# A change to a kernel

A Trainium2 kernel in raw Bass. Each change is traced through the code before it is run; then its result is given, and at the end why.

## The inputs

From the reference program:

~~~python
D_MODEL = 1024
BATCH = 1
SEQ = 256
DEPTH = 2
D_POOL = D_MODEL // 2
POOL_WINDOWS = (2, 4, 8, 16)
N_POOL_GROUPS = len(POOL_WINDOWS)
POOL_GROUP = D_POOL // N_POOL_GROUPS
D_ATTN = D_MODEL // 2
HEAD_DIM = 64
N_HEADS = D_ATTN // HEAD_DIM
DILATED_PATTERNS = ((128, 1), (512, 4), (2048, 16))
Q_BLOCK = 128
D_IN = D_POOL + 3 * D_ATTN
D_FF = 2816
N_EXPERTS = 8
TOP_K = 2
D_FF_EXPERT = 3584
EPS = 1e-6
N_DENSE = (DEPTH + 1) // 2
N_MOE = DEPTH // 2
D_MIX = D_MODEL
N_HEADS_A = 4
N_HEADS_B = 4
N_HEADS_C = D_MIX // HEAD_DIM - N_HEADS_A - N_HEADS_B
ROPE_DIM = HEAD_DIM // 4
ROPE_THETA = 500000.0
MOBA_BLOCK = 256
MOBA_TOPK = 3
DSA_TOPK = 256
IDX_HEADS = 8
IDX_DIM = 64
N_MOD = 9
RMS_EPS = 1e-6
NEG = -1e30
D_IN_2 = sum(SPLIT_SIZES)
_drawn_inputs = setup_inputs
def setup_inputs(seed=0):
    out = dict(first_inputs(seed))
    for name, value in second_inputs(seed + 1).items():
        if name != "x":
            out[name + "_2"] = value
    return out
def setup_inputs(seed=0):
    import zlib
    import numpy as np
    out = dict(_drawn_inputs(seed))
    spreads = {}
    factors = {'b_ada_2': 2.671, 'norm_g_2': 2.771, 'qk_g_2': 8.0, 'out_g_2': 4.263}
    for name, (base, spread) in spreads.items():
        noise = np.random.default_rng([zlib.crc32(name.encode()), seed]).standard_normal(out[name].shape)
        drawn = base * np.exp(spread * noise) if base else spread * noise
        out[name] = __import__('jax').numpy.asarray(drawn.astype(out[name].dtype))
    for name, factor in factors.items():
        out[name] = (out[name] * factor).astype(out[name].dtype)
    return out
~~~

## The kernel

This version passes the check below. Parts that the changes do not touch are left out, as marked.

~~~python
from contextlib import ExitStack
import concourse.bass as bass
import numpy as np
from concourse import mybir
P = 128
T = 256
D = 1024
KB = D // P
TT = T // P
D_FF = 2816
D_FFX = 3584
NE = 8
# ... lines 13 to 17 left out
HD = 64
N_MOD = 9
EPS = 1e-6
NEG = -1e30
# ... lines 22 to 32 left out
IN_COLS = IN1_V, IN2_V
QKV_DST = (4, 5, 8, 9, None, None, None, None, 6, 7, 10, 11)
# ... lines 35 to 41 stand in the diff
ADA_PER = 2 * MODB // 4
ADA_SLOTS = 4
ADA_FFN = (0, 2, 3, 4)
MOD_BATCH = {5: 1, 6: 2, 7: 2, 8: 3, 9: 4, 10: 4}
STREAM = [IN1, OUTP, FF, IN1, OUTP, NE * FX] + [FF, IN2, OUTP, FF] * 2
STARTS = [sum(STREAM[:i]) for i in range(len(STREAM) + 1)]
N_TILES = STARTS[-1]
IN_STAGE = (0, 3, 7, 11)
# ... lines 50 to 52 left out
HEAD_AT = {n: i for i, n in enumerate(HEADS)}
SECOND_AT = {n: i for i, n in enumerate(n for n in HEADS if HEADS[n] in FFN_STAGE)}
CAT_FIRST = 4
# ... lines 56 to 59 left out
SPLITS = [STARTS[i] - (STREAM[MOE_STAGE] if i > MOE_STAGE else 0) for i in range(len(STREAM) + 1)]
SPLIT_INPUTS = ["n0", "c0", "n1", "n2", "c1", "n5", "n6", "c2", "n7", "n8", "n9", "c3", "n10"]
# ... lines 62 to 70 stand in the diff
N_CONST = _at
VEC = {}
_at = 0
for _n, _w in (("norm_mix", 2 * KB), ("norm_ffn", 2 * KB), ("final", KB), ("cat_g", 2 * KB),
               ("norm_g", 6 * KB), ("out_g", 2 * KB), ("qk_g", 8), ("b_ada", 2 * MODB), ("eps", 1)):
    VEC[_n] = (_at, _w)
    _at += _w
N_VEC = _at
EPS_AT = VEC["eps"][0]
def build(nc, x_in, wstream, astream, crow, wpool, wrouter, vectors, consts, out):
    fp32 = mybir.dt.float32
# ... lines 82 to 86 left out
    with ctx:
        def sb(name, shape, dtype=fp32):
            return ctx.enter_context(nc.sbuf_tensor(name, shape, dtype))
        def sem(name):
            return ctx.enter_context(nc.semaphore(name))
# ... lines 92 to 95 left out
        hT = sb("hT", [P, KB, T])
# ... lines 97 to 99 left out
        sq = sb("sq", [P, KB, T])
        proj = sb("proj", [P, 21, T])
# ... lines 102 to 113 left out
        o_sq = sq[:, 0:2, :], proj[:, 6:8, :]
# ... lines 115 to 117 left out
        st_d = branch[:, 0:4 * 2 * (T + P)].rearrange("p (b i t) -> p b i t", b=4, i=2)
        st_a = [sm[:, :, :].rearrange("p k t -> p (k t)")[:, i * (T + P):(i + 1) * (T + P)] for i in range(2)]
        st_a += [spare[:, a:a + T + P] for a in (T + P, 4 * T)]
        norm_s = pT[:, 0:2, :, :].rearrange("p a k t -> p a (k t)")
# ... lines 122 to 130 left out
        zeros = branch[:, 0:D]
# ... lines 132 to 148 left out
        both = sb("both", [P, 3 * KB + 1])
# ... lines 150 to 152 left out
        vec = sb("vec", [P, N_VEC])
        wp = proj[:, 16:20, :].rearrange("p (g h) (i f) -> p (g h i) f", g=4, i=2)
        wr = sb("wr", [P, KB, NE])
        def C(name):
            a, w = CONST[name]
            return cst[:, a:a + w]
        def V(name, i=0, n=None):
            a, w = VEC[name]
            return vec[:, a + i:a + i + (n or 1)]
        ps = ctx.enter_context(nc.psum_tensor("ps", [P, 8, 512], fp32))
        Y = ps[:, 0:4, :].rearrange("p b (h t) -> p (b h) t", h=2)
        SS = ps[:, 6, :]
# ... lines 165 to 219 left out
        css_ready = sem("css_ready")
        o_squares = sem("o_squares")
        co_squares = sem("co_squares")
        cat_root = sem("cat_root")
        cat_ready = sem("cat_ready")
# ... lines 225 to 277 left out
        qsq_ready = sem("qsq_ready")
        qss_ready = sem("qss_ready")
# ... lines 280 to 286 stand in the diff
        ir_ready = sem("ir_ready")
        ir_used = sem("ir_used")
        zt_ready = sem("zt_ready")
        l_ready = sem("l_ready")
        sp_ready = sem("sp_ready")
        spm_ready = sem("spm_ready")
# ... lines 293 to 299 stand in the diff
        counts = {"dve": 0, "act": 0, "pool": 0}
        def after(engine, name, instruction):
# ... lines 302 to 366 left out
            return (2, 4)[h] if h < 2 else (1, 0, 2)[(h - 2) % 3]
        def after_bank(h):
# ... lines 369 to 376 stand in the diff
            if HEADS[n] in FFN_STAGE:
                return slice(half * D, (half + 1) * D)
# ... lines 379 to 382 left out
        def head_half(n, k):
            if HEADS[n] not in FFN_STAGE and n:
                return {0: 0, UP // COLS: 1}.get(k)
            return {0: 0, KB // 2: 1}.get(k)
        Y_COUNT = {}
        done = 0
        for stage in Y_STAGE:
# ... lines 390 to 398 left out
        def _(sp):
# ... lines 400 to 413 left out
            sp.dma_start(vec[:, :], vectors).then_inc(x_loaded, 16)
# ... lines 415 to 417 left out
            for dst, src in ((cst[:, :], consts), (wp[:, :, :], wpool), (wr[:, :, :], wrouter)):
                sp.dma_start(dst, src).then_inc(consts_loaded, 16)
# ... lines 420 to 436 left out
        def _(pool):
# ... lines 438 to 462 left out
            def windows(m):
# ... lines 464 to 467 left out
                for i, step in enumerate((1, 2, 4, 8)):
                    dst = win[i % 2]
# ... lines 470 to 472 left out
                    after(pool, "pool", nc.gpsimd.tensor_scalar(
                        sq[:, i, 16:T], dst[:, i, 32:16 + T], 0.5 / step, None, ALU.mult))
                    after(pool, "pool", nc.gpsimd.tensor_tensor(
                        sq[:, i, 0:16], dst[:, i, 16:32], C("invcnt")[:, i * 16:(i + 1) * 16], ALU.mult))
                    src = dst
                nc.gpsimd.tensor_tensor(sq[:, 0:4, :], sq[:, 0:4, :], upad[:, :, 16:16 + T],
                                        ALU.subtract).then_inc(d_ready, 1)
            def ropes(m):
                n = len(PAIRS) * (m - 2)
                for i, (b, w) in enumerate(PAIRS):
                    pool.wait_ge(rot_ready, n + i + 1)
                    nc.gpsimd.tensor_tensor(proj[:, b:b + w, :], proj[:, b:b + w, :],
                                            C("cos").unsqueeze(1).broadcast_to([P, w, T]), ALU.mult)\
# ... lines 486 to 501 stand in the diff
                for e in range(1, NE):
                    pool.dma_start(slot_rows[e * CAP:(e + 1) * CAP, :], zeros[0:CAP, :]).then_inc(zero_rows, 16)
                pool.dma_start(slot_out[(NE - 1) * CAP:NE * CAP, :], zeros[0:CAP, :]).then_inc(zero_rows, 16)
# ... lines 505 to 507 left out
            def token_rows():
# ... lines 509 to 518 left out
                for tt in range(TT):
                    for j in range(2):
                        nc.gpsimd.indirect_dma_start(
                            ytok[:, tt, j, :], None, slot_out[:, :],
                            bass.IndirectOffsetOnAxis(ap=slot_of[:, j, tt:tt + 1], axis=0)).then_inc(rows_back, 16)
# ... lines 524 to 558 left out
        def _(act):
# ... lines 560 to 572 left out
            def inverse_root(dst, log, squares, eps, scale=1.0):
                after(act, "act", nc.scalar.activation(log, squares, ACT.Ln, scale=scale, bias=eps))
                return nc.scalar.activation(dst, log, ACT.Exp, scale=-0.5)
            def norm(n):
# ... lines 577 to 584 left out
                for k in range(KB):
                    if n:
                        act.wait_ge(x_ready, KB * (n - 1 - (n == 5)) + k + 1)
                    nc.scalar.activation(sq[:, k, :], xT[:, k, :], ACT.Square,
                                         scale=both[:, KB + k:KB + k + 1] if n == 5 else D ** -0.5)\
# ... lines 590 to 597 left out
                inverse_root(norm_s[:, 1, :], norm_s[:, 0, :], SS[:, 0:T],
                             both[:, 3 * KB:3 * KB + 1] if n == 5 else V("eps")).then_inc(norm_root, 1)
# ... lines 600 to 610 left out
                elif n >= 5:
                    for k in range(KB):
# ... lines 613 to 619 left out
                        if n == 5:
                            nc.scalar.activation(hT[:, k, :], xT[:, k, :], ACT.Square).then_inc(final_sq, 1)
# ... lines 622 to 633 left out
            def split_input(name, src, ready, before):
                for k in range(KB):
                    act.wait_ge(ready, before + k + 1)
# ... lines 637 to 653 left out
            def hi_outproj(stage):
                for i in range(2, OUTP):
                    hi_tile(stage, i)
            def in_copies(m, first=0, end=None):
                stage = IN_STAGE[m]
                for n, (i, kind, at, last) in list(enumerate(UNITS[m // 2]))[first:end]:
# ... lines 660 to 666 left out
                    else:
                        if m < 2 and 4 <= at < 8:
                            dst, scale = upad[:, at - 4, 16:16 + T], 1.0
                        else:
                            isq = at in (0, 1, 8, 9) if m < 2 else (13 <= F_ORDER[at] < 17)
                            dst = proj[:, QKV_DST[at] if m < 2 else F_ORDER[at], :]
                            scale = HD ** -0.5 if isq else 1.0
                        nc.scalar.activation(dst, ps[:, bank, 0:T], ACT.Copy, scale=scale).then_inc(in_copied, 1)
                    if last:
                        if i + 2 < STREAM[stage]:
# ... lines 677 to 688 stand in the diff
                    act.wait_ge(il_ready, at + 1)
                    if at >= 8:
# ... lines 691 to 700 left out
            def copy_out(u, b):
                tt = u % 2
# ... lines 703 to 709 stand in the diff
            def copy_turned(u):
                act.wait_ge(pt_ready, u + 1)
                if u >= 8:
                    tt = u % 2
                    act.wait_ge(o_ready, u)
                    dst = pT[:, :, 0:tt + 1, :]
                    src = ps[:, 6:8, :].rearrange("p b (h k t) -> p (b h) k t", h=2, k=TT)[:, :, 0:tt + 1, :]
                elif u % 2 == 0:
                    dst = pT[:, :, u % 4 // 2, :]
                    src = ps[:, 2:4, :].rearrange("p b (h k t) -> p (b h) k t", h=2, k=TT)[:, :, 0, :]
                else:
                    dst = proj[:, 0:4, :].rearrange("p (a b) t -> p a b t", a=2) if u % 4 == 1 else \
                        proj[:, 4:12, :].rearrange("p (a b) t -> p a b t", a=2)[:, :, 0:2, :]
                    src = ps[:, 2:4, :].rearrange("p a (b t) -> p a b t", b=2)
                nc.scalar.activation(dst, src, ACT.Copy).then_inc(pt_copied, 1)
            def pair_squares(m, b):
                act.wait_ge(o_copied, 4 * m + b - 2)
                nc.scalar.activation(proj[:, 12:14, :] if b == 4 else sq[:, 0:2, :], cat[:, b:b + 2, :],
                                     ACT.Square).then_inc(csq_ready, 1)
            def pooled(m):
# ... lines 730 to 733 left out
                                         ACT.Copy).then_inc(z_copied, 1)
                act.wait_ge(z_copied, 2 * (m + 1))
# ... lines 736 to 755 stand in the diff
                    nc.scalar.activation(a_hi[:, k, :], cat[:, k, :], ACT.Copy).then_inc(ah_ready, 1)
            def cat_norm(m):
                second_root(m)
                cat_hi(m, range(CAT_FIRST, KB))
                hi_outproj(IN_STAGE[m] + 1)
            def mixer1(m):
                u, out = 4 * m, IN_STAGE[m] + 1
# ... lines 763 to 794 left out
            def log_term(m, h):
                n = 8 * (m - 2) + h
                act.wait_ge(zt_ready, n + 1)
                if n >= 4:
                    act.wait_ge(sp_ready, n - 3)
                z = ps[:, stick_bank(h), 0:T + P]
                term = st_l[n % 4]
                after(act, "act", nc.scalar.activation(term, z, ACT.Abs))
                after(act, "act", nc.scalar.activation(term, term, ACT.Exp, scale=-1.0))
                nc.scalar.activation(term, term, ACT.Ln, bias=1.0).then_inc(l_ready, 1)
            def stick_exp(m, h):
                g = 8 * (m - 2) + h
                act.wait_ge(arg_ready, g + 1)
                if g >= 4:
                    act.wait_ge(co_ready, g - 3)
                nc.scalar.activation(st_a[g % 4], st_d[:, g % 4, 1, :], ACT.Exp, scale=-1.0).then_inc(a_exp, 1)
# ... lines 811 to 817 stand in the diff
                in_copies(m, 0, 9)
                relus(m, range(4))
# ... lines 820 to 842 left out
                exps(u + 3)
                hi_half(out, 0, 1)
# ... lines 845 to 863 stand in the diff
                log_term(m, 7)
# ... lines 865 to 867 left out
                copy_sticks(m, 1)
# ... lines 869 to 878 stand in the diff
                def chunk(c, r=0, last=False):
# ... lines 880 to 1031 left out
        def _(dve):
# ... lines 1033 to 1040 left out
            def norm(n):
# ... lines 1042 to 1060 left out
                def scaled(k):
                    if n < 4:
                        g = V("norm_ffn" if n % 2 else "norm_mix", (n // 2) * KB + k)
                        nc.vector.scalar_tensor_tensor(hT[:, k, :], xT[:, k, :], g, norm_s[:, 1, :],
                                                       ALU.mult, ALU.mult).then_inc(h_ready, 1)
                    else:
                        by = both[:, 2 * KB + k:2 * KB + k + 1] if n == 5 else gs[:, n - 5, k:k + 1]
                        nc.vector.scalar_tensor_tensor(sq[:, k, :], xT[:, k, :], by, norm_s[:, 1, :],
                                                       ALU.mult, ALU.mult).then_inc(normed, 1)
                def rest(k):
                    dve.wait_ge(ah_ready, KB * e + k + 1)
                    if n >= 5:
                        dve.wait_ge(normed, KB * (n - 5) + k + 1)
                        at = s_at(k)
                        nc.vector.scalar_tensor_tensor(
                            a_lo[:, k, :], sq[:, k, :], mod[:, (n - 5) // 3, at:at + 1], a_hi[:, k, :],
                            ALU.add, ALU.subtract).then_inc(as_ready, 1)
# ... lines 1078 to 1110 left out
            def lo_tiles(stage, tiles):
                for i in tiles:
                    for h in range(2):
                        lo(stage, i, *tile_half(stage, i, h), 2 * (SPLITS[stage] + i) + h, h == 1)
# ... lines 1115 to 1140 left out
            def divided(u):
                nk, buf, at = P * (u % 2 + 1), sm2[u % 2], 16 * (u % 2)
                dve.wait_ge(exp_ready, 4 * (u + 1))
                after(dve, "dve", nc.vector.reciprocal(small[:, at + 8:at + 12], small[:, at + 4:at + 8]))
                nc.vector.tensor_tensor(buf[:, :, 0:nk], buf[:, :, 0:nk],
                                        small[:, at + 8:at + 12].unsqueeze(2).broadcast_to([P, 4, nk]), ALU.mult)\
                    .then_inc(p_ready, 1)
            def cat_scaled(m, p):
                k = p
                if m < 2:
# ... lines 1151 to 1158 stand in the diff
                k = p
                dve.wait_ge(ah_ready, KB * SPLIT_INPUTS.index(f"c{m}") + p + 1)
                dve.wait_ge(cat_ready, KB * m + p + 1)
                nc.vector.tensor_tensor(a_lo[:, k, :], cat[:, k, :], a_hi[:, k, :],
                                        ALU.subtract).then_inc(as_ready, 1)
            def cat_norm(m):
                first = CAT_FIRST
                if m < 2:
                    dve.wait_ge(cat_root, 2 * m + 2)
                cat_scaled(m, first)
                for p in range(first + 1, KB):
                    cat_scaled(m, p)
                    cat_rest(m, p - 1)
                cat_rest(m, KB - 1)
                lo_tiles(IN_STAGE[m] + 1, range(2, OUTP))
            def lo_outproj(m, j, h):
                stage = IN_STAGE[m] + 1
                lo(stage, j, h * TILE // 2, (h + 1) * TILE // 2, 2 * (SPLITS[stage] + j) + h, h == 1)
            def mixer1(m):
# ... lines 1178 to 1192 left out
                dve.wait_ge(cat_root, 2 * m + 1)
                for p in range(first):
                    cat_scaled(m, p)
                lo_outproj(m, 0, 1)
                divided(u + 3)
                for p in range(first):
                    cat_rest(m, p)
                for h in range(2):
                    lo_outproj(m, 1, h)
                cat_norm(m)
            def mixer2(m):
                l = m - 2
# ... lines 1205 to 1215 stand in the diff
                    dve.wait_ge(rot_ready, n + 1)
                    if n >= 2:
                        dve.wait_ge(rope_ready, n - 1)
                    term = rope_t[:, i % 2, 0:w, :]
                    after(dve, "dve", nc.vector.tensor_tensor(
                        term, ps[:, 7 - i % 2, 0:w * T].rearrange("p (b t) -> p b t", t=T),
                        C("sin").unsqueeze(1).broadcast_to([P, w, T]), ALU.mult))
                    dve.wait_ge(cos_ready, n + 1)
                    nc.vector.tensor_tensor(proj[:, b:b + w, :], proj[:, b:b + w, :], term, ALU.add)\
                        .then_inc(rope_ready, 1)
                def indexed(i):
# ... lines 1227 to 1234 left out
                    nc.vector.scalar_tensor_tensor(select[tt][:, 0:nk], relu_l[:, i % 8, 0:nk],
                                                   vtok[:, tt, i % 8:i % 8 + 1], so_far,
                                                   ALU.mult, ALU.add).then_inc(ir_used, 1)
# ... lines 1238 to 1242 left out
                def allowed(tt):
# ... lines 1244 to 1246 left out
                    after(dve, "dve", nc.vector.scalar_tensor_tensor(sc, sc, NEG, C(f"cmask{tt}"),
                                                                     ALU.add, ALU.add))
                def softplus(h):
                    n = 8 * l + h
                    dve.wait_ge(l_ready, n + 1)
                    if n >= 4:
                        dve.wait_ge(a_exp, n - 3)
                    z = ps[:, stick_bank(h), 0:T + P]
                    after(dve, "dve", nc.vector.scalar_tensor_tensor(
                        st_d[:, n % 4, 0, :], z, 0.0, st_l[n % 4], ALU.max, ALU.add))
                    nc.vector.tensor_tensor(st_d[:, n % 4, 1, :], st_d[:, n % 4, 0, :], z,
                                            ALU.subtract).then_inc(sp_ready, 1)
# ... lines 1259 to 1268 stand in the diff
                roped(1)
                roped(2)
                lo_tiles(stage, [4])
# ... lines 1272 to 1276 left out
                lo_tiles(stage, [5])
# ... lines 1278 to 1309 left out
                lo_outproj(m, 0, 0)
                divided(u + 3)
                lo_outproj(m, 0, 1)
# ... lines 1313 to 1317 left out
                exponent(4)
                cat_scaled(m, 0)
# ... lines 1320 to 1337 stand in the diff
                def ada_block(i, n_in, at):
                    dve.wait_ge(ada_in[i % ADA_SLOTS], n_in + 16 * (i // ADA_SLOTS + 1))
                    w = ada_w[:, i % ADA_SLOTS, :]
                    nc.vector.scalar_tensor_tensor(w, w, 1.0, silu_row, ALU.mult, ALU.mult,
                                                   accum_out=at).then_inc(ada_used, 1)
                def chunk(c, r=0, last=False, blocks=()):
# ... lines 1344 to 1372 left out
                    nc.vector.tensor_tensor(hid[:, b, :], sg[:, b, :], hid[:, b, :], ALU.mult).then_inc(hid_raw, 1)
# ... lines 1374 to 1402 left out
            def final_scaled(i):
                if i == 1:
                    dve.wait_ge(final_root, 1)
                if 1 <= i <= KB // 2:
                    for k in (2 * i - 2, 2 * i - 1):
                        nc.vector.scalar_tensor_tensor(xT[:, k, :], xT[:, k, :], V("final", k), norm_s[:, 0, :],
                                                       ALU.mult, ALU.mult).then_inc(x_ready, 1)
# ... lines 1410 to 1421 left out
            def moe_wide():
# ... lines 1423 to 1426 left out
                with nc.vector.Fori(0, NE) as e:
                    nc.vector.tensor_tensor(
                        diag.rearrange("p (t c) -> p t c", t=TT),
                        C("ident").unsqueeze(1).broadcast_to([P, TT, P]),
                        rt[:, 3, :, bass.ds(e, 1)].broadcast_to([P, TT, P]), ALU.mult).then_inc(diag_wide, 1)
# ... lines 1432 to 1447 left out
                    for b in range(4):
# ... lines 1449 to 1451 left out
                        nc.vector.tensor_tensor(x2, x2, ps[:, b, :].rearrange("p (h t) -> p h t", h=2),
                                                ALU.add).then_inc(y_added, 1)
# ... lines 1454 to 1461 left out
            def moe_fast():
# ... lines 1463 to 1466 left out
                def spot(e, tt):
                    nc.vector.tensor_scalar(gplace[:, tt, 0:CAP], C("slots"), rt[:, 1, tt, e:e + 1],
                                            rt[:, 3, tt, e:e + 1], ALU.is_equal, ALU.mult).then_inc(gplace_ready, 1)
                def mix(tt, j):
                    if j == 0:
                        dve.wait_ge(rows_back, 16 * 4)
                        nc.vector.tensor_scalar(ytok[:, tt, 0, :], ytok[:, tt, 0, :], rt[:, 9, tt, 0:1], None,
                                                ALU.mult).then_inc(scaled_row, 1)
                    else:
                        dve.wait_ge(scaled_row, tt + 1)
                        nc.vector.scalar_tensor_tensor(ytok[:, tt, 0, :], ytok[:, tt, 1, :], rt[:, 10, tt, 0:1],
                                                       ytok[:, tt, 0, :], ALU.mult, ALU.add).then_inc(mixed_ready, 1)
                def add(i, half, bank):
# ... lines 1480 to 1482 left out
                    nc.vector.tensor_tensor(x4, x4, ps[:, bank:bank + 2, :].rearrange("p b (h t) -> p (b h) t", h=2),
                                            ALU.add).then_inc(ys_added, 1)
                def expert(n_e, r, last=False):
                    for c in range(FX):
# ... lines 1487 to 1489 left out
                        nc.vector.tensor_tensor(hid[0:CAP, n % 2, 0:P], sg[0:CAP, n % 2, 0:P], ps[0:CAP, 4 + n % 2, P:2 * P],
                                                ALU.mult).then_inc(xmul_ready, 1)
# ... lines 1492 to 1537 left out
            def router():
# ... lines 1539 to 1562 left out
                nc.vector.tensor_tensor(lg, oh1, oh2, ALU.add).then_inc(mask_ready, 1)
# ... lines 1564 to 1603 left out
            def modulation(g):
# ... lines 1605 to 1608 left out
                for n in ((0,), (1, 2), (3,), (4, 5))[g]:
                    l, j = divmod(n, 3)
                    scale = mod[:, l, (3 * j + 1) * KB:(3 * j + 2) * KB]
                    nc.vector.scalar_tensor_tensor(gs[:, n, :], scale, 1.0, V("norm_g", n * KB, KB),
                                                   ALU.add, ALU.mult).then_inc(mod_step, 1)
                    nc.vector.tensor_scalar(hg[:, n, :], mod[:, l, (3 * j + 2) * KB:(3 * j + 3) * KB],
                                            1.0 if j == 1 else 0.5, None, ALU.mult).then_inc(mod_step, 1)
# ... lines 1616 to 1648 left out
        def _(pe):
            mm = nc.tensor.matmul
# ... lines 1651 to 1754 left out
            def between_units(m, n):
                l, u, before = m - 2, 4 * m, UNITS_BEFORE[m]
# ... lines 1757 to 1763 stand in the diff
                    if b < KB:
                        pe.wait_ge(qk_ready, 8 * l + b + w)
                    else:
                        pe.wait_ge(in_copied, before + b - 8 + w)
                    if i >= 2:
# ... lines 1769 to 1782 stand in the diff
                    r = (j % 2) * HD
                    if i == 0:
# ... lines 1785 to 1787 left out
                    mm(ps[:, index_bank(i), 0:P * (tt + 1)], proj[r:r + HD, 8 + j // 2, tt * P:(tt + 1) * P],
                       proj[r:r + HD, 12, 0:P * (tt + 1)], start=True, stop=True).then_inc(il_ready, 1)
                if n == 20:
                    pe.wait_ge(qk_ready, 8 * (l + 1))
# ... lines 1792 to 1805 left out
                    values(u + 1, 1, IDX)
                    turned(u + 2, 0)
# ... lines 1808 to 1816 stand in the diff
                    k = p
                    wait_input(f"c{m}", p)
                    pe.wait_ge(split_ready, 2 * (SPLITS[stage] + i) + k // (KB // 2) + 1)
                    for b in range(i * FB, i * FB + FB):
                        at = k * COLS + (b - i * FB) * P
                        ins = mm3(Y[:, b, :], parts(stage, i, at, at + P),
                                  (a_hi[:, k, :], a_lo[:, k, :]), p == 0 and b % 2 == 0, p == KB - 1)
                        if p == KB - 1:
                            ins.then_inc(split_used if Y_COUNT[stage, b][0] else y_done, 1)
                if m < 2:
# ... lines 1827 to 1834 left out
                    blocks(0, 0)
                    blocks(0, 1)
                    values(u + 3, 1, 256)
                    sums(m, 2)
                    blocks(0, 2)
                    blocks(0, 3)
                    sums(m, 3)
                    for p in range(CAT_FIRST):
                        blocks(1, p)
# ... lines 1844 to 1858 stand in the diff
                        blocks(i, p)
                if m >= 2:
# ... lines 1861 to 1906 left out
            def sums(m, part):
                pe.wait_ge(csq_ready, 3 * m + max(part, 1))
                if part < 2:
                    ins = column_sums(SS[:, 0:T], sq[:, 2 * part:2 * part + 2, :], part == 0, part == 1)
                else:
                    ins = column_sums(ps[:, 7, 0:T], proj[:, 12:14, :] if part == 2 else sq[:, 0:2, :],
                                      part == 2, part == 3)
                if part % 2:
                    ins.then_inc(css_ready, 1)
            def column_sums(o, squares, start=True, stop=True):
# ... lines 1917 to 1949 stand in the diff
                if h < 4:
                    pe.wait_ge(in_copied, UNITS_BEFORE[m] + (25, 25, 26, 27)[h])
                else:
                    pe.wait_ge(sp_ready, 8 * l + h - 2)
                if h == 1:
                    pe.wait_ge(s_used, 4 * m + 4)
                z = ps[:, stick_bank(h), :]
                mm(z[:, 0:T], proj[r:r + HD, 17 + b, 0:P], proj[r:r + HD, 13 + b, :],
                   start=True, stop=True)
                mm(z[:, T:T + P], proj[r:r + HD, 17 + b, P:T], proj[r:r + HD, 13 + b, P:T],
                   start=True, stop=True).then_inc(zt_ready, 1)
            def tails(m, h):
                nn = 8 * (m - 2) + h
                if h == 0:
                    pe.wait_ge(s_used, 4 * m + 4)
                elif h == 1:
                    pe.wait_ge(pt_copied, 4 * m + 4)
                else:
                    pe.wait_ge(arg_ready, nn - 1)
                pe.wait_ge(spm_ready, nn + 1)
                a = ps[:, after_bank(h), :]
                spm = st_d[:, nn % 4, 0, :]
                mm(a[:, 0:T], C("after"), spm[:, 0:T], start=True, stop=False)
                mm(a[:, P:T], ones[:, :], spm[:, T:T + P], start=False, stop=True)
                mm(a[:, T:T + P], C("after"), spm[:, T:T + P], start=True, stop=True).then_inc(af_ready, 1)
            def weigh(m, h):
# ... lines 1976 to 1982 stand in the diff
                    pe.wait_ge(o_copied, 4 * m + 4)
                if h % 2 == 0 and b >= 2:
                    pe.wait_ge(co_copied, 4 * l + b - 1)
                o = ps[r:r + HD, weigh_bank(b), :]
                v0 = IDX + 512 + h * HD
                mm(o[:, 0:T], vtok[:, 0, v0:v0 + HD], st_a[nn % 4][:, 0:T], start=True, stop=False)
                mm(o[:, P:T], vtok[:, 1, v0:v0 + HD], st_a[nn % 4][:, T:T + P], start=False,
                   stop=True).then_inc(co_ready, 1)
# ... lines 1991 to 2021 stand in the diff
                base, stage = chunks_before(f), FFN_STAGE[f]
# ... lines 2023 to 2070 left out
            def router():
# ... lines 2072 to 2097 left out
                mm(ps[:, 7, 2 * NE:3 * NE], ones[:, :], m1, start=False, stop=True).then_inc(pos_ready, 1)
# ... lines 2099 to 2147 left out
            def moe_fast():
                def turn(n, r):
                    pe.wait_ge(xmul_ready, r * FX + (n + 3))
                    pe.wait_ge(xhid_lo, r * FX + (n + 2))
                    nc.tensor.transpose(ps[:, 6, 0:CAP], hid[0:CAP, n % 2, 0:P], C("ident")[0:CAP, 0:CAP]).then_inc(xturn_ready, 1)
# ... lines 2153 to 2271 left out
def _value_tiles(w):
    n = w.shape[1] // 256
    t = w.reshape(KB, P, n, 256).transpose(2, 1, 0, 3).reshape(n, P, 2 * D)
    return np.concatenate([t, np.zeros((n, P, TILE - 2 * D), np.float32)], axis=2)
def _ffn_tiles(wg, wu, wd):
    n = wg.shape[1] // P
    gu = np.stack([w.reshape(KB, P, n, P).transpose(2, 1, 0, 3) for w in (wg, wu)], axis=3)
    return np.concatenate([gu.reshape(n, P, 2 * D), wd.reshape(n, P, D)], axis=2)
def _col(v):
    return np.asarray(v).reshape(-1, P).T
def _constants():
    c = np.zeros((P, N_CONST), np.float32)
    def put(name, a):
        at, w = CONST[name]
        c[:, at:at + w] = a.reshape(P, w)
# ... lines 2287 to 2299 stand in the diff
            rot[h + a + 8, h + a] = -1.0
            rot[h + a, h + a + 8] = 1.0
    put("rot", rot)
    put("after", (i[:, None] > i[None, :]).astype(np.float32))
    for tt in range(TT):
        q = tt * P + i[:, None]
        k = np.arange(P * (tt + 1))[None, :]
        d = q - k
        put(f"cmask{tt}", np.where(d >= 0, 0.0, NEG))
# ... lines 2309 to 2316 stand in the diff
    for h in range(0, P, HD):
        for a in range(16):
            cos[h + a], sin[h + a] = np.cos(ang[:, a % 8]), np.sin(ang[:, a % 8])
    put("cos", cos)
    put("sin", sin)
    put("invcnt", np.broadcast_to(np.concatenate([1.0 / np.minimum(t[:16] + 1, w) for w in (2, 4, 8, 16)]),
                                  (P, 4 * 16)))
    put("iota", np.broadcast_to(np.arange(NE), (P, NE)))
    put("slots", np.broadcast_to(np.arange(CAP), (P, CAP)))
    return c
def kernel(**inputs):
# ... lines 2328 to 2332 left out
    def add(tiles):
# ... lines 2334 to 2346 left out
    for l in range(2):
# ... lines 2348 to 2350 left out
        blocks = np.split(np.concatenate([qa, ka, qb, kb, qi, ki, ki, qc, kc], axis=1), len(F_ORDER), axis=1)
        blocks = [blocks[b] for b in F_ORDER]
# ... lines 2353 to 2385 left out
~~~

## The check

Each version is built for the chip and then run in the instruction-level simulator with its race detector on. The run must end, and the outputs must be finite and agree with the reference within bounds. A version can fail by a data race, a semaphore race, a deadlock, NaN or inf, wrong values, a read of memory that it has not written, or a refusal by the build. The simulator fills memory that was never written with NaN and refuses most reads of bytes that still belong to an earlier tile.

## Change 1, to the kernel above

~~~diff
--- before.py
+++ after.py
@@ -35,7 +35,6 @@
 F_ORDER = (8, 9, 10, 11, 12, 0, 1, 2, 3, 4, 5, 6, 7, 13, 17, 14, 18, 15, 19, 16, 20)
 INDEX_JOBS = {8: range(4), 9: range(4, 8), 10: range(8, 12), 11: range(12, 16)}
 ROPE_JOBS = {4: (0,), 5: (1,), 6: (2,), 17: (3,), 18: (4,), 19: (5,), 20: (6,)}
-SPREAD_JOBS = {16: (0, 1), 17: (2, 3)}
 OUTP = -(-KB // FB)
 FF = D_FF // P
 FX = D_FFX // P
@@ -62,9 +61,9 @@
 Y_STAGE = (1, 2, 4, 5, 6, 8, 9, 10, 12, 13)
 CONST = {}
 _at = 0
-for _n, _w in (("ident", P), ("headsel", KB * 16), ("spread", KB * P), ("rot", P), ("after", P),
+for _n, _w in (("ident", P), ("headmean", P), ("rot", P), ("after", P),
                ("cmask0", P), ("cmask1", T),
-               ("lmult0", P), ("lmult1", T), ("strict", T + P), ("cos", T), ("sin", T),
+               ("lmult0", P), ("lmult1", T), ("strict", T + P), ("barred", T + P), ("cos", T), ("sin", T),
                ("invcnt", 4 * 16), ("iota", NE), ("slots", CAP)):
     CONST[_n] = (_at, _w)
     _at += _w
@@ -280,7 +279,8 @@
         qk_ready = sem("qk_ready")
         rot_ready = sem("rot_ready")
         root_ready = sem("root_ready")
-        spread_ready = sem("spread_ready")
+        o_sums = sem("o_sums")
+        o_rooted = sem("o_rooted")
         cos_ready = sem("cos_ready")
         rope_ready = sem("rope_ready")
         il_ready = sem("il_ready")
@@ -293,7 +293,7 @@
         af_ready = sem("af_ready")
         arg_ready = sem("arg_ready")
         a_exp = sem("a_exp")
-        a_ready = sem("a_ready")
+        barred_ready = sem("barred_ready")
         co_ready = sem("co_ready")
         co_copied = sem("co_copied")
         chain = {e: sem(f"chain_{e}") for e in ("dve", "act", "pool")}
@@ -369,8 +369,8 @@
             return (5, 7)[h % 2]
         def weigh_bank(pair):
             return (4, 3)[pair % 2]
-        def cat_bank(p):
-            return (6, 6, 5, 6)[p // 2]
+        def o_root_of(j):
+            return o_sq[j] if j < 2 else sq[:, j + 2:j + 3, :]
         def index_bank(i):
             return 4 + i % 4
         def head_part(n, half):
@@ -486,16 +486,12 @@
                         .then_inc(cos_ready, 1)
             def sticks(m):
                 n = 8 * (m - 2)
-                for h in range(10):
-                    if h < 8:
-                        pool.wait_ge(sp_ready, n + h + 1)
-                        nc.gpsimd.tensor_tensor(st_d[:, h % 4, 0, :], st_d[:, h % 4, 0, :],
-                                                C("strict"), ALU.mult).then_inc(spm_ready, 1)
-                    if h > 1:
-                        g = h - 2
-                        pool.wait_ge(a_exp, n + g + 1)
-                        nc.gpsimd.tensor_tensor(st_a[g % 4], st_a[g % 4],
-                                                C("strict"), ALU.mult).then_inc(a_ready, 1)
+                for h in range(8):
+                    pool.wait_ge(sp_ready, n + h + 1)
+                    nc.gpsimd.tensor_tensor(st_d[:, h % 4, 0, :], st_d[:, h % 4, 0, :],
+                                            C("strict"), ALU.mult).then_inc(spm_ready, 1)
+                    nc.gpsimd.tensor_tensor(st_d[:, h % 4, 1, :], st_d[:, h % 4, 1, :],
+                                            C("barred"), ALU.add).then_inc(barred_ready, 1)
             def zero_slots():
                 nc.gpsimd.memset(zeros, 0.0).then_inc(zero_set, 1)
                 pool.wait_ge(zero_set, 1)
@@ -677,12 +673,14 @@
                             hi_tile(stage, i + 2)
             def key_squares(m):
                 act.wait_ge(in_copied, UNITS_BEFORE[m] + 15)
-                nc.scalar.activation(hT[:, :, :], proj[:, 0:8, :], ACT.Square, scale=HD ** -0.5)\
+                nc.scalar.activation(hT[:, :, :], proj[:, 0:8, :], ACT.Square)\
                     .then_inc(qsq_ready, 1)
             def key_root(m):
-                act.wait_ge(qss_ready, m - 1)
-                inverse_root(norm_s[0:16, 1, :], norm_s[0:16, 0, :], SS[0:16, 0:T],
-                             vec[0:16, EPS_AT:EPS_AT + 1]).then_inc(root_ready, 1)
+                for g in range(2):
+                    dst = hT[:, 4 * g:4 * g + 4, :]
+                    act.wait_ge(qss_ready, 2 * (m - 2) + g + 1)
+                    inverse_root(dst, dst, ps[:, 4 + 2 * g:6 + 2 * g, :].rearrange("p b (h t) -> p (b h) t", h=2),
+                                 V("eps")).then_inc(root_ready, 1)
             def relus(m, jobs):
                 for i in jobs:
                     nk, at = P * (i // 8 + 1), 16 * (m - 2) + i
@@ -703,7 +701,7 @@
                 act.wait_ge(o_ready, u + 1)
                 o = ps[:, 4 + u % 2 if u < 8 else 3, 0:T].rearrange("p (b t) -> p b t", b=2)
                 if u >= 8:
-                    nc.scalar.activation(o_sq[b // 2][:, :, tt * P:(tt + 1) * P], o, ACT.Square, scale=HD ** -0.5)\
+                    nc.scalar.activation(o_sq[b // 2][:, :, tt * P:(tt + 1) * P], o, ACT.Square)\
                         .then_inc(o_squares, 1)
                 nc.scalar.activation(cat[:, b:b + 2, tt * P:(tt + 1) * P], o, ACT.Copy)\
                     .then_inc(o_copied, 1)
@@ -736,20 +734,15 @@
                 nc.scalar.activation(sq[:, 0:4, :], cat[:, 0:4, :], ACT.Square).then_inc(csq_ready, 1)
             def first_root(m):
                 act.wait_ge(css_ready, 2 * m + 1)
-                if m < 2:
-                    inverse_root(proj[:, 14, :], proj[:, 14, :], SS[:, 0:T], V("eps"), 1.0 / 512)\
-                        .then_inc(cat_root, 1)
-                else:
-                    inverse_root(sq[0:16, 2, :], sq[0:16, 2, :], SS[0:16, 0:T], vec[0:16, EPS_AT:EPS_AT + 1])\
-                        .then_inc(root_ready, 1)
+                inverse_root(proj[:, 14, :], proj[:, 14, :], SS[:, 0:T], V("eps"), 1.0 / 512).then_inc(cat_root, 1)
             def second_root(m):
                 act.wait_ge(css_ready, 2 * m + 2)
-                if m < 2:
-                    inverse_root(proj[:, 15, :], proj[:, 15, :], ps[:, 7, 0:T], V("eps"), 1.0 / 512)\
-                        .then_inc(cat_root, 1)
-                else:
-                    inverse_root(sq[0:16, 3, :], sq[0:16, 3, :], ps[0:16, 7, 0:T], vec[0:16, EPS_AT:EPS_AT + 1])\
-                        .then_inc(root_ready, 1)
+                inverse_root(proj[:, 15, :], proj[:, 15, :], ps[:, 7, 0:T], V("eps"), 1.0 / 512).then_inc(cat_root, 1)
+            def o_root(m, j):
+                dst = o_root_of(j)
+                act.wait_ge(o_sums, 6 * (m - 2) + j + 1)
+                inverse_root(dst, dst, ps[:, 6, 0:dst.shape[1] * T].rearrange("p (b t) -> p b t", t=T), V("eps"))\
+                    .then_inc(o_rooted, 1)
             def cat_hi(m, part):
                 for k in part:
                     act.wait_ge(cat_ready, KB * m + k + 1)
@@ -811,7 +804,7 @@
             def copy_sticks(m, pair):
                 act.wait_ge(co_ready, 8 * (m - 2) + 2 * pair + 2)
                 o = ps[:, weigh_bank(pair), 0:T]
-                nc.scalar.activation(sq[:, 4 + pair, :], o, ACT.Square, scale=HD ** -0.5).then_inc(co_squares, 1)
+                nc.scalar.activation(sq[:, 4 + pair, :], o, ACT.Square).then_inc(co_squares, 1)
                 nc.scalar.activation(cat[:, 4 + pair, :], o, ACT.Copy).then_inc(co_copied, 1)
             def mixer2(m):
                 u, out = 4 * m, IN_STAGE[m] + 1
@@ -845,19 +838,20 @@
                 in_copies(m, 25, 26)
                 copy_out(u + 2, 2)
                 log_term(m, 0)
+                log_term(m, 1)
                 in_copies(m, 26, 27)
                 copy_turned(u + 3)
-                log_term(m, 1)
+                log_term(m, 2)
                 copy_out(u + 3, 2)
-                log_term(m, 2)
                 stick_exp(m, 0)
                 log_term(m, 3)
                 stick_exp(m, 1)
                 log_term(m, 4)
                 stick_exp(m, 2)
-                first_root(m)
+                o_root(m, 0)
                 log_term(m, 5)
                 stick_exp(m, 3)
+                o_root(m, 1)
                 log_term(m, 6)
                 stick_exp(m, 4)
                 copy_sticks(m, 0)
@@ -869,10 +863,15 @@
                 cat_hi(m, range(2))
                 stick_exp(m, 7)
                 cat_hi(m, range(2, 4))
+                o_root(m, 2)
+                copy_sticks(m, 2)
                 hi_half(out, 1, 1)
-                copy_sticks(m, 2)
                 copy_sticks(m, 3)
-                cat_norm(m)
+                for j in range(3, 6):
+                    o_root(m, j)
+                    cat_hi(m, [j + 1])
+                cat_hi(m, [7])
+                hi_outproj(out)
             def ffn(f, n):
                 base, stage = chunks_before(f), FFN_STAGE[f]
                 q0, i0 = SPLITS[stage], STARTS[stage]
@@ -1151,8 +1150,9 @@
                     g, by = V("cat_g", m * KB + k), proj[:, 14 + k // 4, :]
                 else:
                     g = V("out_g", (m - 2) * KB + k)
-                    by = ps[:, cat_bank(p), (k % 2) * T:(k % 2 + 1) * T]
-                    dve.wait_ge(spread_ready, KB * (m - 2) + KB // 2 + p // 2 + 1)
+                    j = k // 2 if k < 4 else k - 2
+                    by = o_root_of(j)[:, k % 2 if k < 4 else 0, :]
+                    dve.wait_ge(o_rooted, 6 * (m - 2) + j + 1)
                 nc.vector.scalar_tensor_tensor(cat[:, k, :], cat[:, k, :], g, by,
                                                ALU.mult, ALU.mult).then_inc(cat_ready, 1)
             def cat_rest(m, p):
@@ -1205,11 +1205,10 @@
                 tiles = STREAM[IN_STAGE[m]]
                 def qk_scaled(blocks):
                     for b in blocks:
-                        dve.wait_ge(spread_ready, KB * l + b // 2 + 1)
+                        dve.wait_ge(root_ready, 2 * l + b // 4 + 1)
                         nc.vector.scalar_tensor_tensor(proj[:, b, :], proj[:, b, :],
                                                        qkg[:, 4 * l + b // 2:4 * l + b // 2 + 1],
-                                                       ps[:, 4 + b // 2 % 2, (b % 2) * T:(b % 2 + 1) * T],
-                                                       ALU.mult, ALU.mult).then_inc(qk_ready, 1)
+                                                       hT[:, b, :], ALU.mult, ALU.mult).then_inc(qk_ready, 1)
                 def roped(i):
                     b, w = PAIRS[i]
                     n = len(PAIRS) * l + i
@@ -1259,10 +1258,10 @@
                 def exponent(h):
                     g = 8 * l + h
                     dve.wait_ge(af_ready, g + 1)
-                    dve.wait_ge(sp_ready, g + 1)
+                    dve.wait_ge(barred_ready, g + 1)
                     nc.vector.tensor_tensor(st_d[:, g % 4, 1, :], st_d[:, g % 4, 1, :],
                                             ps[:, after_bank(h), 0:T + P], ALU.add).then_inc(arg_ready, 1)
-                stage, u = IN_STAGE[m], 4 * m
+                stage, out, u = IN_STAGE[m], IN_STAGE[m] + 1, 4 * m
                 lo_tiles(stage, [2])
                 roped(0)
                 lo_tiles(stage, [3])
@@ -1320,18 +1319,21 @@
                 cat_scaled(m, 1)
                 softplus(6)
                 exponent(5)
+                cat_scaled(m, 2)
+                cat_scaled(m, 3)
                 softplus(7)
                 exponent(6)
-                cat_scaled(m, 2)
-                cat_scaled(m, 3)
                 exponent(7)
-                for k in range(2):
+                for k in range(4):
                     cat_rest(m, k)
                 lo_outproj(m, 1, 0)
-                for k in range(2, 4):
+                cat_scaled(m, 4)
+                lo_outproj(m, 1, 1)
+                cat_rest(m, 4)
+                for k in range(5, KB):
+                    cat_scaled(m, k)
                     cat_rest(m, k)
-                lo_outproj(m, 1, 1)
-                cat_norm(m)
+                lo_tiles(out, range(2, OUTP))
             def ffn(f, n):
                 base, stage = chunks_before(f), FFN_STAGE[f]
                 q0, i0 = SPLITS[stage], STARTS[stage]
@@ -1757,7 +1759,11 @@
                 if n == 15:
                     pe.wait_ge(qsq_ready, l + 1)
                     pe.wait_ge(ir_ready, 16 * (l + 1))
-                    head_sums(qss_ready, SS, [(b, hT[:, b, :]) for b in range(KB)])
+                    for b in range(KB):
+                        ins = mm(ps[:, 4 + b // 2, (b % 2) * T:(b % 2 + 1) * T], C("headmean"), hT[:, b, :],
+                                 start=True, stop=True)
+                        if b % 4 == 3:
+                            ins.then_inc(qss_ready, 1)
                 for j in ROPE_JOBS.get(n, ()):
                     b, w = PAIRS[j]
                     i = len(PAIRS) * l + j
@@ -1769,14 +1775,6 @@
                         pe.wait_ge(rope_ready, i - 1)
                     mm(ps[:, 7 - j % 2, 0:w * T], C("rot"), proj[:, b:b + w, :], start=True, stop=True)\
                         .then_inc(rot_ready, 1)
-                for p in SPREAD_JOBS.get(n, ()):
-                    pe.wait_ge(root_ready, 3 * l + 1)
-                    if p >= 2:
-                        pe.wait_ge(qk_ready, 8 * l + 2 * p - 2)
-                    for b in (2 * p, 2 * p + 1):
-                        ins = mm(ps[:, 4 + p % 2, (b % 2) * T:(b % 2 + 1) * T], C("spread")[0:16, b * P:(b + 1) * P],
-                                 norm_s[0:16, 1, :], start=True, stop=True)
-                    ins.then_inc(spread_ready, 1)
                 for i in INDEX_JOBS.get(n, ()):
                     at = 16 * l + i
                     tt, j = divmod(i, 8)
@@ -1808,9 +1806,10 @@
                 if n == 25:
                     values(u + 2, 0, IDX + 256)
                     logits(m, 0)
+                    logits(m, 1)
                 if n == 26:
                     turned(u + 3, 1)
-                    logits(m, 1)
+                    logits(m, 2)
             def outproj1(m):
                 stage, u = IN_STAGE[m] + 1, 4 * m
                 def blocks(i, p):
@@ -1844,15 +1843,12 @@
                 else:
                     pe.wait_ge(sp_ready, 8 * (m - 1))
                     blocks(0, 0)
+                    o_sum(m, 4)
                     blocks(0, 1)
-                    cat_sums(m, 1)
                     blocks(0, 2)
+                    o_sum(m, 5)
                     blocks(0, 3)
-                    blocks(1, 0)
-                    blocks(1, 1)
-                    cat_spread(m, 2)
-                    cat_spread(m, 3)
-                    for p in range(2, CAT_FIRST):
+                    for p in range(CAT_FIRST):
                         blocks(1, p)
                 for i in range(2):
                     for p in range(CAT_FIRST, KB):
@@ -1917,33 +1913,23 @@
                 for b in range(2):
                     ins = mm(o, ones[:, :], squares[:, b, :], start=start and b == 0, stop=stop and b == 1)
                 return ins
-            def cat_sums(m, g):
+            def o_sum(m, j):
                 l = m - 2
-                if g == 0:
+                if j == 0:
                     pe.wait_ge(pt_copied, 4 * m + 4)
-                    pe.wait_ge(o_squares, 4 * (l + 1))
-                    head_sums(css_ready, SS, [(b, o_sq[b // 2][:, b % 2, :]) for b in range(4)])
                 else:
-                    pe.wait_ge(arg_ready, 8 * (l + 1))
-                    pe.wait_ge(co_squares, 4 * (l + 1))
-                    head_sums(css_ready, ps[:, 7, :], [(b, sq[:, b, :]) for b in range(4, 8)])
-            def cat_spread(m, j):
-                l = m - 2
-                pe.wait_ge(root_ready, 3 * l + j // 2 + 2)
-                if j in (1, 3):
-                    pe.wait_ge(cat_ready, KB * m + 2 * j)
-                for k in (2 * j, 2 * j + 1):
-                    ins = mm(ps[:, cat_bank(k), (k % 2) * T:(k % 2 + 1) * T],
-                             C("spread")[0:16, k * P:(k + 1) * P], sq[0:16, 2 + j // 2, :], start=True, stop=True)
-                ins.then_inc(spread_ready, 1)
+                    pe.wait_ge(o_rooted, 6 * l + j)
+                if j < 2:
+                    pe.wait_ge(o_squares, 4 * l + 2 * j + 2)
+                else:
+                    pe.wait_ge(co_squares, 4 * l + j - 1)
+                squares = o_root_of(j)
+                for b in range(squares.shape[1]):
+                    ins = mm(ps[:, 6, b * T:(b + 1) * T], C("headmean"), squares[:, b, :], start=True, stop=True)
+                ins.then_inc(o_sums, 1)
             def mixer1(m, n):
                 inproj(m, n)
                 outproj1(m)
-            def head_sums(ready, o, squares):
-                for i, (b, sq_b) in enumerate(squares):
-                    ins = mm(o[0:16, 0:T], C("headsel")[:, b * 16:(b + 1) * 16], sq_b,
-                             start=i == 0, stop=i == len(squares) - 1)
-                ins.then_inc(ready, 1)
             def logits(m, h):
                 l = m - 2
                 r, b = (h % 2) * HD, h // 2
@@ -1976,7 +1962,7 @@
                 l = m - 2
                 nn = 8 * l + h
                 r, b = (h % 2) * HD, h // 2
-                pe.wait_ge(a_ready, nn + 1)
+                pe.wait_ge(a_exp, nn + 1)
                 if h == 0:
                     pe.wait_ge(sp_ready, 8 * l + 2)
                 if h == 2:
@@ -1991,31 +1977,31 @@
             def mixer2(m, n):
                 u = 4 * m
                 inproj(m, n)
-                logits(m, 2)
+                tails(m, 0)
                 values(u + 3, 1, IDX + 256)
                 logits(m, 3)
-                tails(m, 0)
+                tails(m, 1)
                 logits(m, 4)
-                tails(m, 1)
-                cat_sums(m, 0)
-                logits(m, 5)
                 tails(m, 2)
                 weigh(m, 0)
-                logits(m, 6)
+                o_sum(m, 0)
+                logits(m, 5)
                 tails(m, 3)
                 weigh(m, 1)
-                cat_spread(m, 0)
-                logits(m, 7)
+                o_sum(m, 1)
+                logits(m, 6)
                 tails(m, 4)
                 weigh(m, 2)
+                logits(m, 7)
                 tails(m, 5)
                 weigh(m, 3)
-                cat_spread(m, 1)
                 tails(m, 6)
                 weigh(m, 4)
                 tails(m, 7)
                 weigh(m, 5)
+                o_sum(m, 2)
                 weigh(m, 6)
+                o_sum(m, 3)
                 weigh(m, 7)
                 outproj1(m)
             def ffn(f, n, norm_n):
@@ -2287,13 +2273,7 @@
     i = np.arange(P)
     t = np.arange(T)
     put("ident", np.eye(P))
-    sel = np.zeros((P, KB, 16))
-    for b in range(KB):
-        sel[i, b, 2 * b + i // HD] = 1.0
-    put("headsel", sel)
-    spread = np.zeros((P, KB, P))
-    spread[0:16] = sel.transpose(2, 1, 0)
-    put("spread", spread)
+    put("headmean", np.where(i[:, None] // HD == i[None, :] // HD, 1.0 / HD, 0.0))
     rot = np.zeros((P, P))
     for h in range(0, P, HD):
         for a in range(8):
@@ -2309,8 +2289,9 @@
         many = sum(((d >= 0) & (d <= w) & (d % s == 0)).astype(np.float32)
                    for w, s in ((128, 1), (512, 4), (2048, 16)))
         put(f"lmult{tt}", np.where(many > 0, np.log(np.maximum(many, 1.0)), NEG))
-    put("strict", np.concatenate([(i[:, None] < t[None, :]), (P + i[:, None] < t[None, P:])], axis=1)
-        .astype(np.float32))
+    strict = np.concatenate([(i[:, None] < t[None, :]), (P + i[:, None] < t[None, P:])], axis=1)
+    put("strict", strict.astype(np.float32))
+    put("barred", np.where(strict, 0.0, -NEG))
     inv = np.float32(500000.0) ** (-np.arange(0, 16, 2, dtype=np.float32) / np.float32(16))
     ang = t.astype(np.float32)[:, None] * inv.astype(np.float32)[None, :]
     cos, sin = np.ones((P, T), np.float32), np.zeros((P, T), np.float32)
~~~

### Trace

1. The diff, hunk by hunk.
 - Tables: `SPREAD_JOBS` goes; `headsel` and `spread` become `headmean`; `barred` is added.
 - Semaphores: `o_sums`, `o_rooted` and `barred_ready` replace `spread_ready` and `a_ready`.
 - Helpers: `o_root_of(j)` replaces `cat_bank`.
 - Pool `sticks`: the mask after the exponential becomes an add of `barred` before it.
 - ACT: the squares lose their scale, `key_root` works on hT and banks 4-7 in two parts, and `o_root` uses bank 6. `log_term` 1 and 2 and the last sticks move.
 - DVE: the factors come from SBUF, `exponent` waits on `barred_ready`, and the tail is rewritten.
 - PE: key means go to banks 4-7, the spread matmuls go, `logits` 1 and 2 move earlier, and `o_sum` and `mixer2` are reordered.
 - Constants are generated to match.

2. Do the numbers agree? The old factor was the sum of (x/8)^2 over 64 rows. The new one is the sum of x^2 times 1/64, over the same rows of each half. `headmean` is symmetric, so its orientation is harmless, and every output row already holds its head's mean. The values are equal.

3. Does the mask survive? For barred positions `-NEG` is +1e30, and `exponent` adds a finite tail sum. `ACT.Exp` with `scale=-1.0` then gives exp(-1e30) = 0, and elsewhere 0 is added. This matches multiplying by 0 or 1, with no overflow.

4. Is the stick ring safe? Head 0 uses slot 0: softplus writes both planes, Pool waits `sp_ready`, masks plane 0 and adds to plane 1. `exponent` waits `barred_ready` g+1 and `af_ready` g+1. Head 4 reuses slot 0 after `a_exp` n-3, which follows `arg_ready` and so both the Pool add and the tails matmul. Head 7 uses slot 3 the same way. `st_a` is now written only by ACT. `weigh` waits `a_exp` nn+1, and the next write waits `co_ready` g-3. Closed.

5. Do the moved logits meet old bank users? Head 1 uses bank 4 and waits `s_used` 4m+4; `exps(u + 3)` stands before `in_copies(m, 25, 26)` on ACT, so that wait can be met. Head 2 uses bank 1 after 26 copies, and head 3 bank 0 after 27. `log_term(m, 1)` now precedes `copy_turned(u + 3)`, and `zt_ready` comes from n == 25, so no cycle shows. The placement of `st_l` is left out, so its aliases cannot be followed.

6. Can the output means deadlock or overlap? `o_sum(0)` waits `pt_copied`, which frees bank 6, and `o_squares` 4l+2. Each later sum waits `o_rooted` 6l+j, so the preceding read of bank 6 has ended. `o_sum(1)` wants 4l+4, and sticks j = 2..5 want `co_squares` 4l+1..4l+4, issued by `copy_sticks` 0..3. ACT issues `o_root` 0, 1 and 2, then `copy_sticks` 2 and 3, then roots 3-5. PE issues `o_sum` 2 after `weigh` 5 and `o_sum` 3 after `weigh` 6. Root 2 does not need weigh 6 or 7, so no loop closes.

7. Are the output factors indexed correctly? k = 0,1 gives j 0; k = 2,3 gives j 1; k = 4..7 gives j 2..5, which is `sq[:, 4..7]`. Counts 6l+1..6l+6 match. `cat_hi` 4, 5 and 6 follow roots 3, 4 and 5, while DVE `cat_scaled` 4 needs root 2 only. `lo_outproj(m, 1, 1)` follows `cat_scaled` 4, and `hi_half(out, 1, 1)` precedes roots 3-5. No cycle appears there.

8. Are two started matmuls in one bank harmful? The Trainium skill's PSUM page says `first_mm` clears bits over the bank, not data. Halves at columns 0 and 256 are each written once with no accumulation, so the first half survives.

9. Are banks 4-7 free when the key means are written? Index jobs used `4 + i % 4`, and PE waits `ir_ready` 16(l+1), so all sixteen ACT reads are over. The earlier ropes for blocks 8-12 were read before the index jobs. Those writes are ordered.

10. Who orders the next writer of banks 6 and 7? `key_root` g = 0 reads banks 4,5 and raises `root_ready` to 2l+1; g = 1 then reads banks 6,7 and raises it to 2l+2. DVE `qk_scaled` for b = 0..3 waits only 2l+1. Rope job 3 at n = 17 writes `7 - 3 % 2` = bank 6, and job 4 at n = 18 writes bank 7. Their PE wait for b below KB is `qk_ready` 8l+b+w. If pairs 3 and 4 begin at blocks 0 and 2, these are 8l+2 and 8l+4, both reachable with only g = 0 complete.

11. Does another wait on those PE paths cover g = 1? `rope_ready` i-1 concerns earlier ropes: at j = 3 the second rope, at j = 4 the third. Neither follows the second root. The removed spread jobs waited `root_ready` 3l+1, which covered the whole former root, and their outputs lived in banks 4,5, apart from the ropes. Now g = 1's Ln reads 1024 columns of banks 6,7 while DVE scales two 256-column blocks. PE may then start the rotation into bank 6. The PSUM page makes PE write against ACT read on one bank and quadrant a collision.

12. Could a projection wait cover it indirectly? If unit 15's copy is queued on ACT after `key_root`, the unit 17 bank wait may order both. The ACT lines between the first relus and `exps(u + 3)`, PAIRS, and the unit bank waits are left out. Nothing printed supplies that edge.

13. The arithmetic, the stick ring, the bank 6 chain and the tail hold. The forecast is a possible PSUM race at banks 6,7 between the second key root and ropes 3 and 4. It is weakened by the unseen copy order, which could close it. Should the version pass, this is its riskiest access.

Verdict before the run: it fails with a data race (chance of passing: 50 in 100).

### Result

The version failed with a data race.

~~~text
PsumBankConflict: PSUM bank conflict (core 0): PE WRITE(ps) and the earlier Activation READ(ps) both use PSUM bank 6, partitions 0-31, and nothing orders them: the earlier instruction is Activation instruction #1750 and engine PE is only synchronized with Activation instructions through #1749.
Prior Instruction I-6199 : ACT Activation wait:S[qss_ready]>=2 out=[dt.float32@hT_set+1024:[[2048, 128], [1, 1024]]] in=[dt.float32@ps_set+3072:[[4096, 128], [1, 1024]], dt.float32@vec_set+272:[[273, 128], [1, 1]], 1, 0] func=ActivationFunctionType.Ln  update:S[chain_act]++1
Current Instruction I-27947 :  PE Matmult wait:S[rope_ready]>=2 out=[dt.float32@ps_set+3072:[[4096, 128], [1, 512]]] in=[dt.float32@proj_set:[[5376, 128], [1, 512]], dt.float32@cst_set+256:[[2744, 128], [1, 128]]] start_tensor_calc=True stop_tensor_calc=True tile_size=(128, 128) tile_position=(0, 0)  update:S[rot_ready]++1
~~~

## Trying a fix

Step 10 found this fault: `ps_set+3072` is bank 6, the earlier Activation is the `Ln` of `key_root` with g = 1, and `rope_ready>=2` marks rope job 3 at l = 0. PE must wait for `root_ready` 2l+2; waiting there leaves `qk_scaled` split.

~~~diff
--- before.py
+++ after.py
@@ -1769,4 +1769,5 @@
                     i = len(PAIRS) * l + j
                     if b < KB:
+                        pe.wait_ge(root_ready, 2 * l + 2)
                         pe.wait_ge(qk_ready, 8 * l + b + w)
                     else:
~~~

The new wait puts both key roots before every PE rotation of blocks 0 to 7, so banks 6 and 7, and later uses of 4 and 5, are clear of ACT reads. The count is met from n = 15; the removed n = 16 spread wait suggests that ACT can reach `key_root` early enough. The risk left is a second fault hidden by this one, most likely in the moved `log_term` calls with unseen `st_l` aliases or in the unseen DVE order. Chance of passing: 75 in 100.

The patched version passed the check.

The pass confirms that the added wait cures the fault for the simulator; the patched version was not run on a chip. Bank 6 is not free before part 1's Ln ends, and `qk_scaled` stays split. The wait also takes in part 1's Exp, which works only on `hT`, because `root_ready` is raised after it; the bank alone would not ask for that. "PE must wait" is too strong: a DVE wait for 2l+2 before `qk_ready` could also order it. That all later rotations lie below KB rests on the left-out `PAIRS`; if so, their repeated waits add nothing.

## Why change 1 failed

The deciding rule is the check's own: two engines on one PSUM bank and the same partitions need an order between them. A count that releases the operands of a matmul does not by itself free its output bank. Before the change, PE itself waited for the whole key root in the spread jobs at n = 16, ahead of ropes 3 and 4.

A chip could be harmed. The Trainium skill's PSUM page says a TensorE write and a ScalarE read on one bank and quadrant at once raise an error and can return wrong data. The actual overlap on a chip is not run.

The trace in hindsight. Steps 10 and 11 decided it, and both hold. Step 10 guessed that pair 3 begins at block 0, since `PAIRS` is left out; the message confirms it with `proj_set` offset 0 and 512 columns. Its guess for pair 4 is not shown by the message. Step 12 left open a cover through unit 15's copy; the result settles that nothing orders the Ln before job 3. Steps 5 and 9 rest partly on left-out lines: the increments of `s_used` and the older waits on banks 4 to 7. The bank 7 race named for job 4 is absent from the patched version, because that job follows job 3's new wait on PE.

To carry over. When one activation over PSUM is split into parts with a count each, check that every later write by another engine into those banks is ordered, directly or through another engine, after the part that reads them. The count that released the writer's operands may cover only another part.
